# A change to a kernel

A Trainium2 kernel in raw Bass. Each change is traced through the code before it is run; then its result is given, and at the end why.

## The inputs

From the reference program:

~~~python
D_MODEL = 2048
BATCH = 1
SEQ = 256
DEPTH = 1
N_MIXERS = 2
HEAD_DIM = 128
GDN_QK_HEADS = D_MODEL // HEAD_DIM
GDN_V_HEADS = 2 * GDN_QK_HEADS
GDN_CONV = 4
GDN_CHUNK = 64
GDN_DQK = GDN_QK_HEADS * HEAD_DIM
GDN_DV = GDN_V_HEADS * HEAD_DIM
GDN_CONV_CH = 2 * GDN_DQK + GDN_DV
GDN_IN = GDN_CONV_CH + GDN_DV + 2 * GDN_V_HEADS
NSA_Q_HEADS = D_MODEL // HEAD_DIM
NSA_KV_HEADS = NSA_Q_HEADS // 4
NSA_GROUP = NSA_Q_HEADS // NSA_KV_HEADS
N_BRANCH = 3
CMP_LEN = 32
CMP_STRIDE = 16
SLC_LEN = 64
SLC_TOP = 16
WINDOW = 512
NSA_QBLOCK = 64
NSA_DQ = NSA_Q_HEADS * HEAD_DIM
NSA_DKV = NSA_KV_HEADS * HEAD_DIM
NSA_IN = NSA_DQ + 6 * NSA_DKV + NSA_Q_HEADS * N_BRANCH
_FF_RAW = -(-8 * D_MODEL // 3)
D_FF = -(-_FF_RAW // 256) * 256
ROPE_THETA = 10000.0
POS_OFFSET_MAX = 32768
LN_EPS = 1e-5
NORM_EPS = 1e-6
ALPHA_DN = (2 * DEPTH) ** 0.25
BETA_DN = (8 * DEPTH) ** -0.25
CHUNK = 64
CONV_WIDTH = D_MODEL
CONV_K = 3
SSM_WIDTH = D_MODEL // 2
SSM_GROUP = 16
SSM_STATE = 64
def setup_inputs(seed=0):
    out = dict(first_inputs(seed))
    for name, value in second_inputs(seed + 1).items():
        if name != "x":
            out[name + "_2"] = value
    return out
def setup_inputs(seed=0):
    import zlib
    import numpy as np
    out = dict(_drawn_inputs(seed))
    spreads = {}
    factors = {'mod_b': 4.884,
     'ln_b': 3.617,
     'gdn_norm_w': 3.353,
     'norm_g_2': 5.887,
     'a_re_2': 64.0,
     'a_im_2': 64.0,
     'log_dt_2': 64.0,
     'b_re_2': 64.0,
     'b_im_2': 64.0,
     'c_re_2': 64.0,
     'c_im_2': 64.0,
     'b_glu_2': 200.0,
     'final_g_2': 22.039,
     'd_skip_2': 4.817,
     'w_glu_2': 7.005,
     'w_out_b_2': 4.262}
    for name, (base, spread) in spreads.items():
        noise = np.random.default_rng([zlib.crc32(name.encode()), seed]).standard_normal(out[name].shape)
        drawn = base * np.exp(spread * noise) if base else spread * noise
        out[name] = __import__('jax').numpy.asarray(drawn.astype(out[name].dtype))
    for name, factor in factors.items():
        out[name] = (out[name] * factor).astype(out[name].dtype)
    return out
~~~

## The kernel

This version passes the check below. Parts that the changes do not touch are left out, as marked.

~~~python
import math
from contextlib import ExitStack
import concourse.bass as bass
import concourse.mybir as mybir
F32 = mybir.dt.float32
F32R = mybir.dt.float32r
ALU = mybir.AluOpType
ACT = mybir.ActivationFunctionType
P = 128
T = 256
TT = T // P
D = 2048
KD = D // P
NH = 32
NQK = 16
NIT = NQK // 2
VH = 4
GQ, GK, GV, GZ, GB, GA = 0, 2048, 4096, 8192, 12288, 12320
FF = 5632
KF = FF // P
PAIRS = 32
ALPHA = 2.0 ** 0.25
LN_EPS = 1e-5
EPS = 1e-6
LEVELS = (2, 4, 8, 16, 32)
BIG = -1.0e30
V_MODB, V_C, V_FG = 0, 96, 112
V_LNG, V_LNB, V_NG, V_CW2 = 128, 160, 192, 208
V_CW = 256
V_NW, V_BGLU, V_DSK = 512, 513, 521
V_ROWS = (128, 128, 128, 128, 17)
def order(*names):
    return {n: i + 1 for i, n in enumerate(names)}
PEO = order("ssq", "rows", "vtok", "gram", "ktok", "t2", "x2", "tx2", "u2", "x4", "tx4", "u4", "x8",
            "tx8", "u8", "x16", "tx16", "u16", "x32", "tx32", "u32", "x64", "ux64", "v0", "s", "o0", "r",
            "qs", "v1", "o1", "mod", "otr")
VO = order("scal", "qkn", "dt", "lt", "u2", "at", *[f"{a}{s}" for s in LEVELS for a in ("x", "t")],
# ... lines 38 to 44 stand in the diff
N_GDN = NCH * (NIT + 1)
RING = 3
PAUSE = (1, 4)
CK_FF = 40
CK_FB = CK_FF + 16
CK_FD = CK_FB + 24 * (KF // 4 - 1)
CK_HYB = CK_FD + 8
CK_MIX = CK_HYB + 32
CK_GA = CK_MIX + 128
CK_GLU = CK_GA + 8
CK_TAIL = CK_GLU + 8
CK_LAST = CK_TAIL + 3 * 28
CK_O = CK_LAST + 20
CK_END = CK_O + 32
AHEAD = 3
W_GDN = 128 * (NIT + 1)
def out_chunk(t):
    if t < 8:
        return t // 4, 12 + t % 4, t % 4 == 3
    return 2 + (t - 8) // 16, (t - 8) % 16, (t - 8) % 16 == 15
FIRST = [(g, 2 * c + i) for c in range(4) for g in range(3) for i in range(2)]
def chunk_of(g, n):
# ... lines 67 to 79 left out
def build(nc, A, out):
    ctx = ExitStack()
    with ctx:
        def sb(name, shape, dt=F32):
            return ctx.enter_context(nc.sbuf_tensor(name, shape, dt))
        def sem(name):
            return ctx.enter_context(nc.semaphore(name))
# ... lines 87 to 124 left out
        pend = take(8, T)
        zpend = take(VH, T)
        qk = take(4, T)
# ... lines 128 to 133 left out
        sqb = Xb.rearrange("p a b -> p (a b)")
# ... lines 135 to 146 left out
        rowm = take(2, VH, P)
# ... lines 148 to 246 left out
        glu = take(8, T)
        gat = take(4, T)
        assert at[0] <= ya_at
        at[0] = gb_at
        gbt = take(4, T)
        mt = glu[:, 0:4, :]
        fg_row = xT[:].rearrange("p k t -> p (k t)")[:, 0:D]
        def halves(bank):
            return bank[:].rearrange("p (t n) -> p t n", t=TT)
        pg = [ctx.enter_context(nc.psum_tensor(f"pg{i}", [P, 1024], F32)) for i in range(2)]
        pd = [ctx.enter_context(nc.psum_tensor(f"pd{i}", [P, 1024], F32)) for i in range(2)]
        s_vec = sem("s_vec")
        s_x = sem("s_x")
        s_res = sem("s_res")
        s_wba = sem("s_wba")
        s_w = [sem(f"s_w{i}") for i in range(4)]
        s_mod = [sem(f"s_mod{i}") for i in range(4)]
        s_mw = [sem(f"s_mw{i}") for i in range(2)]
        s_hi = sem("s_hi")
        s_low = sem("s_low")
        s_pk = sem("s_pk")
        s_mt = sem("s_mt")
# ... lines 269 to 274 stand in the diff
        s_pe = sem("s_pe")
        s_v = sem("s_v")
        s_a = sem("s_a")
        s_g = sem("s_g")
        s_cst = sem("s_cst")
        s_p0 = sem("s_p0")
        s_a0 = sem("s_a0")
        s_v0 = sem("s_v0")
        s_vv, s_aa, s_gg = sem("s_vv"), sem("s_aa"), sem("s_gg")
        s_ev = sem("s_ev")
        s_hg = sem("s_hg")
        s_mv = sem("s_mv")
        s_rs = sem("s_rs")
        s_xn = sem("s_xn")
        s_tr = sem("s_tr")
        s_hx = sem("s_hx")
        s_hn = sem("s_hn")
        s_x2 = sem("s_x2")
        s_sq = sem("s_sq")
        s_bc = sem("s_bc")
        s_bd = sem("s_bd")
        s_be = sem("s_be")
        s_fin = sem("s_fin")
        s_sg = sem("s_sg")
        s_hc = sem("s_hc")
        s_lc = sem("s_lc")
        s_ck = sem("s_ck")
        s_oh = sem("s_oh")
        s_os = sem("s_os")
        s_hm = sem("s_hm")
        s_dn = sem("s_dn")
        s_raw = sem("s_raw")
        s_craw = [sem(f"s_craw{i}") for i in range(2)]
        s_braw = sem("s_braw")
        s_pp = sem("s_pp")
        s_ap = sem("s_ap")
        s_vx = sem("s_vx")
        s_vp = sem("s_vp")
        s_uz = sem("s_uz")
        s_cg = sem("s_cg")
        s_vo = sem("s_vo")
        s_tp = sem("s_tp")
        s_bg = sem("s_bg")
        s_za = sem("s_za")
        s_ya = sem("s_ya")
        s_cur = sem("s_cur")
        s_tab = sem("s_tab")
        s_xp = sem("s_xp")
        s_h = sem("s_h")
        s_yp = sem("s_yp")
        s_yt = sem("s_yt")
        s_gate = sem("s_gate")
        s_gel = sem("s_gel")
        s_glu = sem("s_glu")
# ... lines 329 to 339 left out
            def link(ins):
                n[0] += 1
                ins.then_inc(own, 1)
                eng.wait_ge(own, n[0])
# ... lines 344 to 359 left out
        def _(sp):
            def mod_load(t):
                if t >= 4:
                    sp.wait_ge(s_acc, t - 3)
                k, ch = 4 * (t % 4), MOD_SEQ[t // 4]
                sp.dma_start(wm[t % 4], mod_w[:, k:k + 4, ch * 512:(ch + 1) * 512]).then_inc(s_mod[t % 4], 16)
            with nc.allow_non_contiguous_dma("small vectors"):
# ... lines 367 to 383 left out
                vrow(V_NW, A["gdn_norm_w"])
                vrow(V_BGLU, one(A["b_glu_2"][0]))
                vrow(V_DSK, A["d_skip_2"][0].rearrange("(r a) c -> r (a c)", r=8))
                assert len(rows) == N_VEC
                for dst, src in rows:
                    sp.dma_start(dst, src).then_inc(s_vec, 16)
                for t in range(4):
                    mod_load(t)
                sp.dma_start(xtok, A["x"][0].rearrange("(t p) n -> p t n", p=P)).then_inc(s_x, 16)
                sp.dma_start(wba.rearrange("p (k n) -> p k n", k=KD), w_in[:, :, GB:GB + 64]).then_inc(s_wba, 16)
                sp.dma_start(alog[0:NH, 0:1], A["gdn_a_log"].rearrange("a h -> h a")).then_inc(s_wba, 16)
                sp.dma_start(alog[0:NH, 1:2], A["gdn_dt_bias"].rearrange("a h -> h a")).then_inc(s_wba, 16)
            def gdn_load(g, c):
                sp.wait_ge(s_low, g * NCH + (c + 1))
                grp, kp = chunk_of(g, c)
                dst, k = wraw[c % 4], slice(2 * kp, 2 * kp + 2)
                if grp == 0:
                    sp.dma_start(dst[:, :, 0:256], w_in[:, k, bass.ds(g * 256 + GQ, 256)]).then_inc(s_w[c % 4], 16)
                    sp.dma_start(dst[:, :, 256:512], w_in[:, k, bass.ds(g * 256 + GK, 256)]).then_inc(s_w[c % 4], 16)
                else:
                    sp.dma_start(dst, w_in[:, k, bass.ds(g * 512 + (GV if grp == 1 else GZ), 512)]).then_inc(s_w[c % 4], 16)
            for n in range(4):
# ... lines 406 to 422 stand in the diff
                    gdn_load(j + 1, c)
            for c in range(NCH):
                sp.wait_ge(s_low, NIT * NCH + (c + 1))
                g, k = c // 12, slice(2 * (c % 12), 2 * (c % 12) + 2)
                for i in range(2 if c < 8 else 1):
                    n = 256 if c < 8 else 512
                    col = 512 * g + 256 * i
                    sp.dma_start(wraw[c % 4][:, :, 256 * i:256 * i + n], w_out[:, k, col:col + n])\
                        .then_inc(s_w[c % 4], 16)
            def load(j, per, c, src):
                if isinstance(j, int) and c < 4:
                    sp.wait_ge(s_low, N_GDN + c + 1)
                sp.wait_ge(s_lc, j * per + (c + 1))
                sp.dma_start(wraw[c % 4], src).then_inc(s_w[c % 4], 16)
            def loads(j, per, c, w, first, n, cols=0):
                for t in range(n):
                    src = w[:, 2 * t:2 * t + 2, first:]
                    load(j, per, c + t, src[:, :, bass.ds(cols, 512)])
            def down_loads(j, per, c, k):
                for n in range(4):
                    for t in range(2):
                        load(j, per, c + 2 * n + t, w_down[:, bass.ds(k * 4 + 2 * t, 2), n * 512:(n + 1) * 512])
# ... lines 445 to 479 left out
        def _(pool):
            link, restart = chain(pool, s_gg)
            def mod_load(base, t):
                pool.wait_ge(s_acc, base + (t - 1))
                k = t % 4
                pool.dma_start(mw[t % 2], mod_w[:, 4 * k:4 * k + 4, bass.ds(base * 128 + (t // 4) * 512, 512)])\
                    .then_inc(s_mw[t % 2], 16)
            def low(g, c):
                pool.wait_ge(s_hi, g * NCH + (c + 1))
                nc.gpsimd.tensor_tensor(wl[c % RING][:], wraw[c % 4], wh[c % RING][:].bitcast(F32), ALU.subtract)\
                    .then_inc(s_low, 1)
            nc.gpsimd.memset(ones[:], 1.0).then_inc(s_cst, 1)
            for c, v in enumerate((EPS, LN_EPS, LN_QSCALE, 1.0)):
                nc.gpsimd.memset(cst[:, c:c + 1], v).then_inc(s_cst, 1)
            link(nc.gpsimd.memset(ident[:], 0.0))
            nc.gpsimd.affine_select(out=ident[:], in_=ident[:], compare_op=ALU.not_equal, fill=1.0, base=0,
                                    pattern=[[-1, P]], channel_multiplier=1).then_inc(s_cst, 1)
            link(nc.gpsimd.memset(mneg[:], 0.0))
            nc.gpsimd.affine_select(out=mneg[:], in_=mneg[:], compare_op=ALU.is_ge, fill=BIG, base=0,
                                    pattern=[[1, P]], channel_multiplier=-1).then_inc(s_cst, 1)
            for s, m in [(1, m1t)] + list(msk.items()):
                link(nc.gpsimd.memset(m[:], 0.0))
                nb = P // (2 * s)
                half = m[:].rearrange("p (b two s) -> p b two s", two=2, s=s)
                v = half[:, :, 1, :] if s == 1 else half[:, :, 0, :]
                lo, hi = (0, 0) if s == 1 else (s, 2 * s - 1)
                link(nc.gpsimd.memset(v, 1.0))
                link(nc.gpsimd.affine_select(out=v, in_=v, compare_op=ALU.is_ge, fill=0.0, base=-lo,
                                             pattern=[[-2 * s, nb], [0, s]], channel_multiplier=1))
                nc.gpsimd.affine_select(out=v, in_=v, compare_op=ALU.is_ge, fill=0.0, base=hi,
# ... lines 510 to 527 stand in the diff
                        mod_load(it * 8 + 32, t // 2 - 1)
                if not o_low:
                    for t in range(RING):
                        low(it + 2, t)
            def o_low(i):
                pool.wait_ge(s_oh, i + 1)
                k = slice(4 * i, 4 * i + 4)
                flat4 = lambda x: x.rearrange("p a b -> p (a b)")
                nc.gpsimd.tensor_tensor(flat4(o_s[1][:, k, :]), flat4(oT[:, k, :]), flat4(o_s[0][:, k, :]).bitcast(F32),
                                        ALU.subtract).then_inc(s_os, 1)
            gcT = gx[:, 3, :]
            pool.sem_inc(s_low, 4)
            for t in range(NCH):
                low(0, t)
            for t in range(RING):
                low(1, t)
            pool.wait_ge(s_p0, 13)
            pool.wait_ge(s_v0, V0["tok"])
            with pool.Fori(0, NIT - 1) as j:
                batch(j)
            batch(NIT - 1, o_low)
            restart()
            pool.wait_ge(s_v, NIT * len(VO))
# ... lines 551 to 570 left out
            def tables(j, q):
# ... lines 572 to 583 left out
                tt(c, c, ta, ALU.subtract)
# ... lines 585 to 611 left out
        def _(pe):
# ... lines 613 to 642 left out
            def gchunk(g, c):
                first_g = isinstance(g, int) and g == 0
                grp, kp = chunk_of(g, c)
                if c == 0 and not first_g:
                    pe.wait_ge(s_zo, g)
                    pe.wait_ge(s_cd, g * 2 - 1)
                if c == 8 and not first_g:
                    pe.wait_ge(s_cd, g * 2)
                if c == 16 and not first_g:
                    pe.wait_ge(s_cd, g * 2 + 1)
                pe.wait_ge(s_low, g * NCH + (c + 5))
                bank, first, last = pg[grp % 2], kp == 0, kp == 7
                if first_g and grp == 2:
                    bank = pd[1]
                for n in range(4):
                    for k in range(2):
                        for i, (w, x) in enumerate(((wh, 0), (wh, 1), (wl, 0))):
                            m = nc.tensor.matmul(bank[:, n * T:(n + 1) * T], w[c % RING][:, k, n * P:(n + 1) * P],
                                                 h_s[x][:, 2 * kp + k, :], skip_group_check=True,
                                                 start=(first and k == 0 and i == 0 and n % 2 == 0),
                                                 stop=(last and k == 1 and i == 2))
                m.then_inc(s_pk, 1)
            def ochunk(c):
                if c == 0:
                    pe.wait_ge(s_zo, NIT)
                if c == 12:
                    pe.wait_ge(s_cd, NIT * 2)
                pe.wait_ge(s_low, NIT * NCH + (c + 5))
                g, kp = c // 12, c % 12
                if c < 12:
                    pe.wait_ge(s_os, kp // 2 + 1)
                for h in range(TT):
                    for k in range(2):
                        for i, (x, w) in enumerate(((0, wh), (0, wl), (1, wh))):
                            m = nc.tensor.matmul(halves(pg[g])[:, h, :], o_s[x][:, 2 * kp + k, h * P:(h + 1) * P],
                                                 w[c % RING][:, k, :], skip_group_check=True,
                                                 start=(kp == 0 and k == 0 and i == 0), stop=False)
                m.then_inc(s_pk, 1)
            def gate_sums(c):
                for w in range(2):
                    for k in range(4 * c, 4 * c + 4):
                        for i, (a, x) in enumerate(((0, 0), (0, 1), (1, 0))):
                            m = nc.tensor.matmul(pd[0][:, 512 + w * T:512 + (w + 1) * T],
                                                 wb[a][:, k * 64 + w * NH:k * 64 + w * NH + P], h_s[x][:, k, :],
                                                 start=(k == 0 and i == 0 and w == 0), stop=(k == KD - 1 and i == 2),
                                                 skip_group_check=True)
                return m
            mod_sums(0)
            mod_sums(1)
            pe.wait_ge(s_wb2, 1)
            for c in range(4):
                pe.wait_ge(s_h3, c + 1)
                if c < 3:
                    mod_sums(2 * c + 2)
                m = gate_sums(c)
                if c == 3:
# ... lines 699 to 710 left out
            def delta(it):
                bp, bv, ba, bg = it * len(PEO), it * len(VO), it * len(AO), it * len(GO)
                def V(name): pe.wait_ge(s_v, bv + VO[name])
                def Ac(name): pe.wait_ge(s_a, ba + AO0 + AO[name])
                pe.wait_ge(s_g, bg + GO["sq"])
                pe.wait_ge(s_v, bv)
                for n in range(2):
                    m = nc.tensor.matmul(pd[0][:, n * 512:(n + 1) * 512], ones[:], sqb[:, n * 512:(n + 1) * 512],
                                         start=True, stop=True)
                m.then_inc(s_pe, 1)
                pe.wait_ge(s_g, bg + GO["rowm"])
                for n in range(2):
                    m = nc.tensor.matmul(pd[1][:, n * 512:(n + 1) * 512], ones[0:NH, :],
                                         rowm[0:NH, n].rearrange("p a b -> p (a b)"), start=True, stop=True)
# ... lines 725 to 734 left out
                for w in range(2):
                    for c in range(TT):
                        for h in range(2):
                            m = nc.tensor.matmul(pd[0][:, w * 512 + (c * 2 + h) * P:w * 512 + (c * 2 + h + 1) * P],
                                                 qk[:, 2 + h, c * P:(c + 1) * P],
                                                 qk[:, (2 if w == 0 else 0) + h, c * P:(c + 1) * P],
# ... lines 741 to 743 left out
                for h in range(2):
                    m = tr(pd[1][:, h * P:(h + 1) * P], qk[:, 2 + h, 0:P])
# ... lines 746 to 805 left out
                for h in range(VH):
                    m = nc.tensor.matmul(pd[1][:, h * P:(h + 1) * P], qk[:, 2 + h // 2, P:T], Sb[:, h, :],
                                         start=True, stop=True)
                m.then_inc(s_pe, 1)
                for h in range(VH):
                    m = nc.tensor.matmul(pd[1][:, 512 + h * P:512 + (h + 1) * P], qk[:, h // 2, P:T], Sb[:, h, :],
# ... lines 812 to 828 left out
                pe.wait_ge(s_acc, it * 8 + 40)
# ... lines 830 to 840 left out
            def beside(steps, project):
                next(steps)
                for c in range(1, NCH):
# ... lines 844 to 849 left out
            with pe.Fori(0, NIT - 2) as j:
                beside(delta(j), lambda c: gchunk(j + 1, c))
                gchunk(j + 2, 0)
            beside(delta(NIT - 2), lambda c: gchunk(NIT - 1, c))
            ochunk(0)
            beside(delta(NIT - 1), ochunk)
# ... lines 856 to 870 left out
                    for k in range(2):
                        for i, (x, w) in enumerate(((0, wh), (0, wl), (1, wh))):
                            m = nc.tensor.matmul(halves(bank)[:, h, :], act[x][:, k0 + k, h * P:(h + 1) * P],
                                                 w[s][:, k, :], skip_group_check=True,
                                                 start=(first and k == 0 and i == 0),
                                                 stop=(last and k == 1 and i == 2))
                m.then_inc(s_ck, 1)
            def tgroup(j, per, c, bank, act, n, need=None):
                for t in range(n):
                    if need:
                        need(t)
                    tchunk(j, per, c + t, bank, act, 2 * t, t == 0, t == n - 1)
            def row_of(bank, col):
                for k in range(8):
                    m = nc.tensor.matmul(bank[:, k * P:(k + 1) * P], modt[:, col + k:col + k + 1].broadcast_to([P, P]),
                                         ident[:], start=(k % 4 == 0), stop=(k % 4 == 3), skip_group_check=True)
                return m
            def group(j, per, c, bank, act, n, need=None, k0=0):
                for t in range(n):
                    if need:
                        need(t)
                    chunk(j, per, c + t, bank, act, k0 + 2 * t, t == 0, t == n - 1)
            for t in range(CK_FF):
                g, k, last = out_chunk(t)
                if t < 8:
                    pe.wait_ge(s_os, k // 2 + 1)
                elif t == 8:
                    pe.wait_ge(s_ev, 1)
                elif t == 24:
                    pe.wait_ge(s_ev, 2)
                tchunk(0, 0, t, pg[g % 2], o_s, 2 * k, g >= 2 and k == 0, last)
                if t == 4:
                    pe.wait_ge(s_v, NIT * len(VO))
                    for i in range(2):
                        m = row_of(pd[i], 2 * KD + 8 * i)
                    m.then_inc(s_pp, 1)
                if t == 15:
                    pe.wait_ge(s_ap, 1)
                    pe.wait_ge(s_raw, 48)
                    pe.wait_ge(s_craw[1], 128)
                    pe.wait_ge(s_vx, 1)
                    for c in range(3):
                        m = tr(pd[0][:, c * PAIRS:(c + 1) * PAIRS], araw[0:PAIRS, c, :])
                    m.then_inc(s_pp, 1)
                    for c in range(8):
                        m = tr(pd[1][:, c * P:(c + 1) * P], craw[1][:, c, :])
                    m.then_inc(s_pp, 1)
                if t == 19:
                    pe.wait_ge(s_craw[0], 128)
                    pe.wait_ge(s_ap, 2)
                    for c in range(8):
# ... lines 922 to 948 left out
            def down(j, per, c, it):
                pe.wait_ge(s_hg, it + 1)
                for n in range(4):
                    pe.wait_ge(s_dn, it * 4 + (n + 1))
# ... lines 953 to 1032 left out
        def _(act):
# ... lines 1034 to 1040 left out
            a(condt[:], vc[:, V_C:V_C + KD], ACT.Silu).then_inc(s_a0, 1)
# ... lines 1042 to 1047 left out
            def gh(g, c):
                act.wait_ge(s_w[c % 4], g * 128 + gdn_bytes(g, c))
                act.wait_ge(s_pk, g * NCH + (c + 1))
# ... lines 1051 to 1063 left out
                link(a(bT[0:NH], aT[0:NH], ACT.Abs))
                nc.scalar.preload_act_table_set("natural_log_exp_and_others")
                link(a(bT[0:NH], bT[0:NH], ACT.Exp, scale=-1.0))
                a(bT[0:NH], bT[0:NH], ACT.Ln, bias=cst[0:NH, 3:4]).then_inc(s_a0, 1)
                a(alog[0:NH, 2:3], alog[0:NH, 0:1], ACT.Exp).then_inc(s_a0, 1)
            def gate_tokens():
                act.wait_ge(s_p0, 15)
                act.wait_ge(s_v0, V0["gc"])
                a(tk[:, 0:4, :].rearrange("p a b -> p (a b)"), pd[0][:, 512:512 + 4 * NH], ACT.Copy).then_inc(s_a0, 1)
                a(tk[:, 4, :], pd[0][:, 512 + NH:512 + 2 * NH], ACT.Exp).then_inc(s_a0, 1)
                a(tk[:, 6, :], pd[0][:, 512 + 4 * NH:512 + 5 * NH], ACT.Exp).then_inc(s_a0, 1)
            def tap(g, grp):
                if isinstance(g, int) and g == 0:
                    act.wait_ge(s_pk, 20 + 2 * grp + RING)
                else:
                    act.wait_ge(s_pk, g * NCH + (8 * (grp + 1) + RING))
                for n in range(4):
                    a(pend[:, grp * 4 + n, :], pg[grp][:, n * T:(n + 1) * T], ACT.Copy,
                      scale=cwc[:, 3, grp * 4 + n:grp * 4 + n + 1]).then_inc(s_cv, 1)
            def z_out(g):
                act.wait_ge(s_pk, g * NCH + (NCH + RING))
                a(zpend.rearrange("p a b -> p (a b)"), (pd[1] if isinstance(g, int) and g == 0 else pg[0])[:], ACT.Copy)\
# ... lines 1086 to 1092 stand in the diff
                a(zT.rearrange("p a b -> p (a b)"), zpend.rearrange("p a b -> p (a b)"), ACT.Silu).then_inc(s_a, 1)
            def delta(it):
                bp, bv = it * len(PEO), it * len(VO)
                def PEw(name): act.wait_ge(s_pe, bp + PEO[name])
                def V(name): act.wait_ge(s_v, bv + VO[name])
                def squares(n0):
                    for n in range(n0, n0 + VH):
                        link(a(Xb[:, n, :], ob[:, n, :], ACT.Square, accum_out=ssq[:, n:n + 1]))
                restart()
                nc.scalar.preload_act_table_set("natural_log_exp_and_others")
                PEw("ssq")
                link(a(rnb, pd[0][:], ACT.Ln, bias=cst[:, 0:1]))
                link(a(rnb[:, 0:512], rnb[:, 0:512], ACT.Exp, scale=-0.5, bias=cst[:, 2:3]))
                a(rnb[:, 512:1024], rnb[:, 512:1024], ACT.Exp, scale=-0.5).then_inc(s_a, 1)
                V("dt")
                a(dTb.rearrange("p a b -> p (a b)"), dTb.rearrange("p a b -> p (a b)"), ACT.Exp).then_inc(s_a, 1)
                yield
                PEw("vtok")
                a(vtok.rearrange("p a b -> p (a b)"), pd[0][:], ACT.Copy).then_inc(s_a, 1)
                yield
                PEw("ktok")
                for h in range(VH):
                    m = a(kg0[:, h, :], pd[1][:, (h // 2) * P:(h // 2 + 1) * P], ACT.Copy, scale=tkc[:, 6, h:h + 1])
                m.then_inc(s_a, 1)
                yield
                PEw("t2")
                a(Tb.rearrange("p a b -> p (a b)"), pd[1][:], ACT.Copy).then_inc(s_a, 1)
                yield
                par = 0
                for s in LEVELS:
                    PEw(f"u{s}")
                    a(Ub.rearrange("p a b -> p (a b)"), pd[par][:], ACT.Copy).then_inc(s_a, 1)
# ... lines 1125 to 1129 left out
                m.then_inc(s_a, 1)
                yield
                PEw("s")
                a(Sb.rearrange("p a b -> p (a b)"), pd[0][:, 0:512], ACT.Copy).then_inc(s_a, 1)
# ... lines 1134 to 1137 left out
                m.then_inc(s_a, 1)
# ... lines 1139 to 1144 left out
                m.then_inc(s_a, 1)
                yield
                V("o1")
                squares(VH)
                link(a(rstd, ssq, ACT.Ln, scale=1.0 / P, bias=cst[:, 0:1]))
                a(rstd, rstd, ACT.Exp, scale=-0.5).then_inc(s_a, 1)
                yield
            STEP_AT = (1, 3, 4, 6, 9, 11, 13, 15, 17, 19, 20, 21, 22, 23)
            act.wait_ge(s_v0, V0["cw"])
            gate_logs()
            gh(0, 21)
            gh(0, 22)
            tap(0, 0)
            gh(0, 23)
            tap(0, 1)
            gate_tokens()
            gh(1, 0)
            gh(1, 1)
            z_out(0)
            gh(1, 2)
            silus(0)
            silu_z(0)
# ... lines 1167 to 1172 stand in the diff
                        gh(j + 2, t - 22)
                    else:
                        act.wait_ge(s_pk, N_GDN + t - 21)
                        high(0, 0, t - 22)
                    if t == 8 and taps:
                        tap(j + 1, 0)
                    if t == 16 and taps:
# ... lines 1180 to 1187 stand in the diff
                z_out(j + 1)
                if more:
                    more()
                gh(j + 2, 2)
                silus(j + 1)
                act.wait_ge(s_v, j * len(VO) + VO["og"])
                silu_z(j + 1)
            fl = lambda x: x.rearrange("p a b -> p (a b)")
            def high(j, per, c):
                act.wait_ge(s_w[c % 4], j * (4 * per) + (W_GDN + 16 * (c // 4 + 1)))
                act.wait_ge(s_ck, j * per + (c + 1))
                a(wh[c % 4][:], wraw[c % 4], ACT.Copy).then_inc(s_hc, 1)
            def stream(j, per, c, n, events={}):
                for t in range(n):
                    if not (isinstance(j, int) and c + t + AHEAD >= CK_END):
                        high(j, per, c + t + AHEAD)
                    if t in events:
                        events[t]()
            def used(j, per, c):
                act.wait_ge(s_ck, j * per + (c + 5))
            def o_high(i):
                k = slice(4 * i, 4 * i + 4)
                a(fl(o_s[0][:, k, :]), fl(oT[:, k, :]), ACT.Copy).then_inc(s_oh, 1)
            with act.Fori(0, NIT - 2) as j:
# ... lines 1212 to 1218 stand in the diff
            act.wait_ge(s_v, NIT * len(VO))
            o_high(7)
            def ga1_out():
                act.wait_ge(s_pp, 1)
                a(ga1_row[:, 0:1024], pd[0][:], ACT.Copy, bias=1.0)
                a(ga1_row[:, 1024:D], pd[1][:], ACT.Copy, bias=1.0).then_inc(s_ap, 1)
            def prep0():
                act.wait_ge(s_pp, 2)
                a(fl(prm[:, 0:3, :]), pd[0][:, 0:3 * PAIRS], ACT.Copy).then_inc(s_ap, 1)
                act.wait_ge(s_pp, 3)
                a(BC[:, :, 3, :], pd[1][:].rearrange("p (t s) -> p t s", s=P), ACT.Copy, scale=-1.0).then_inc(s_ap, 1)
            def prep1():
                act.wait_ge(s_pp, 4)
                a(BC[:, :, 2, :], pd[0][:].rearrange("p (t s) -> p t s", s=P), ACT.Copy).then_inc(s_ap, 1)
            def prep2():
                act.wait_ge(s_vx, 2)
                a(prm[:, 8, :], prm[:, 7, :], ACT.Sin)
                a(prm[:, 9, :], prm[:, 7, :], ACT.Sin, scale=0.5).then_inc(s_ap, 1)
                nc.scalar.preload_act_table_set("natural_log_exp_and_others")
            def prep3():
                act.wait_ge(s_pp, 5)
# ... lines 1240 to 1266 left out
            def gates(j, per, c, it):
                used(j, per, c)
                if not isinstance(it, int):
                    act.wait_ge(s_hm, it)
                a(fl(sg), pg[0][:], ACT.Silu).then_inc(s_sg, 1)
# ... lines 1272 to 1291 left out
            def out_zb(j):
                used(j, 16, CK_HYB + 15)
                a(fl(zb[:, bass.ds(j * 4, 4), :]), pg[1][:], ACT.Silu).then_inc(s_uz, 1)
# ... lines 1295 to 1307 left out
            def out_za(j):
                used(j, 32, CK_MIX + 31)
                a(fl(szb), pg[1][:], ACT.Silu).then_inc(s_za, 1)
# ... lines 1311 to 1356 left out
        def _(dve):
# ... lines 1358 to 1378 left out
            def hidden_first(c):
# ... lines 1380 to 1393 left out
                v.tensor_tensor(l4, x4, h4.bitcast(F32), ALU.subtract).then_inc(s_h3, 1)
# ... lines 1395 to 1411 left out
            def gate_weights():
                dve.wait_ge(s_wb1, 1)
                v.tensor_tensor(wb[1][:, 0:1024], wba, wb[0][:, 0:1024].bitcast(F32), ALU.subtract)
                v.tensor_tensor(wb[1][:, 1024:NWB], wba[:, 0:96], wb[0][:, 1024:NWB].bitcast(F32), ALU.subtract)\
                    .then_inc(s_wb2, 1)
            for i in range(8):
# ... lines 1418 to 1422 left out
                elif i and i % 2 == 0:
# ... lines 1424 to 1429 left out
            def taps(g):
# ... lines 1431 to 1433 left out
            taps(0).then_inc(s_v0, 1)
# ... lines 1435 to 1446 left out
            def conv(g, grp):
                for sh in range(1, 4):
                    if sh == 1:
                        dve.wait_ge(s_cv, g * 8 + 4 * grp + 4)
                    for n in range(4):
                        tile = grp * 4 + n
                        m = stt(out=pend[:, tile, sh:T], in0=pg[grp][:, n * T:(n + 1) * T - sh],
                                scalar=cwc[:, 3 - sh, tile:tile + 1], in1=pend[:, tile, sh:T],
# ... lines 1455 to 1462 left out
            def delta(it, mods):
                bp, ba, bv = it * len(PEO), it * len(AO), it * len(VO)
                def PEw(name): dve.wait_ge(s_pe, bp + PEO[name])
                def Ac(name): dve.wait_ge(s_a, ba + AO0 + AO[name])
# ... lines 1467 to 1469 left out
                link(v.tensor_copy(tkc, tk[:, :, bass.ds(it * VH, VH)]))
                if mods:
                    done(taps(it + 1))
# ... lines 1473 to 1475 left out
                done(v.tensor_tensor(qk.rearrange("p a b -> p (a b)"), qk.rearrange("p a b -> p (a b)"), rnb, ALU.mult))
                PEw("rows")
                for c in range(TT):
                    for h in range(VH):
                        n = c * VH + h
                        m = stt(out=dTb[:, n, :], in0=pd[1][:, n * P:(n + 1) * P], scalar=tkc[:, c, h:h + 1], in1=mneg[:],
                                op0=ALU.subtract, op1=ALU.min)
# ... lines 1483 to 1494 left out
                done(v.tensor_tensor(Ub, bc_heads(ident), Ub, ALU.subtract))
# ... lines 1496 to 1503 left out
                for s in LEVELS:
# ... lines 1505 to 1509 left out
                    done(v.tensor_tensor(Tf, Tf, pd[par][:], ALU.subtract))
# ... lines 1511 to 1519 left out
                done(v.tensor_tensor(Uf, Uf, pd[0][:], ALU.subtract))
# ... lines 1521 to 1536 left out
            def columns(it):
                def PEw(name): dve.wait_ge(s_pe, it * len(PEO) + PEO[name])
                PEw("mod")
                v.tensor_tensor(modt[:, bass.ds(it * 8 + 32, 8)], pd[1][:, 0:8],
                                vc[:, bass.ds(it * 8 + V_MODB + 32, 8)], ALU.add).then_inc(s_v, 1)
            def finish(it):
                def PEw(name): dve.wait_ge(s_pe, it * len(PEO) + PEO[name])
                PEw("otr")
                dve.wait_ge(s_a, it * len(AO) + AO0)
                for c in range(TT):
                    m = stt(out=oT[:, bass.ds(it * VH, VH), c * P:(c + 1) * P],
# ... lines 1548 to 1558 left out
            with dve.Fori(0, NIT - 1) as j:
# ... lines 1560 to 1563 left out
                        first = conv(j + 1, 0)
                    if 4 <= t < 7:
                        next(first)
                    if t == 12:
                        second = conv(j + 1, 1)
                    if 12 <= t < 15:
                        next(second)
                    mods(j * 8 + 32, t)
                columns(j)
                finish(j)
            fl = lambda x: x.rearrange("p a b -> p (a b)")
            def low(j, per, c):
                dve.wait_ge(s_hc, j * per + (c + 1))
                v.tensor_tensor(wl[c % 4][:], wraw[c % 4], wh[c % 4][:].bitcast(F32), ALU.subtract).then_inc(s_lc, 1)
            def stream(j, per, c, n, events={}):
                for t in range(n):
                    if not (isinstance(j, int) and c + t + AHEAD >= CK_END):
                        low(j, per, c + t + AHEAD)
                    if t in events:
                        events[t]()
            def used(j, per, c):
                dve.wait_ge(s_ck, j * per + (c + 5))
            dve.sem_inc(s_lc, 4)
            dve.wait_ge(s_oh, 1)
            v.tensor_tensor(fl(o_s[1][:, 0:4, :]), fl(oT[:, 0:4, :]), fl(o_s[0][:, 0:4, :]).bitcast(F32),
                            ALU.subtract).then_inc(s_os, 1)
            steps = delta(NIT - 1, False)
            for t in range(17):
                next(steps, None)
                mods(NIT * 8 + 24, t)
            low(0, 0, 0)
            low(0, 0, 1)
            columns(NIT - 1)
            finish(NIT - 1)
            low(0, 0, 2)
            dve.wait_ge(s_oh, 8)
            v.tensor_tensor(fl(o_s[1][:, 28:32, :]), fl(oT[:, 28:32, :]), fl(o_s[0][:, 28:32, :]).bitcast(F32),
                            ALU.subtract).then_inc(s_os, 1)
            def factors():
                restart()
                lng, lnb = vc[:, V_LNG:V_LNG + KD], vc[:, V_LNB:V_LNB + KD]
                link(v.tensor_scalar(sc2p, modt[:, 4 * KD:5 * KD], 1.0, None, ALU.add))
                link(v.tensor_tensor(g1, lng, sc2p, ALU.mult))
                link(v.tensor_tensor(b1, lnb, sc2p, ALU.mult))
                link(v.tensor_tensor(b1, b1, modt[:, 3 * KD:4 * KD], ALU.add))
                restart()
            def wide(row, g):
                return row[:, 512 * g:512 * (g + 1)].unsqueeze(1).broadcast_to([P, TT, 512])
            def scaled(g, bank, row):
                link(v.tensor_tensor(halves(bank), halves(bank), wide(row, g), ALU.mult))
            def stats(g):
                for t in range(TT):
                    link(v.bn_stats(bst[:, t, g, :], res[:, t, 512 * g:512 * (g + 1)]))
            def mean_var():
                for t in range(TT):
                    m = v.bn_aggr(mv[:, t, :], bst[:, t].rearrange("p a b -> p (a b)"))
                m.then_inc(s_mv, 1)
            def parts(dst, k, src):
                link(v.tensor_copy(fl(dst[0][:, k, :]), fl(src)))
                return v.tensor_tensor(fl(dst[1][:, k, :]), fl(src), fl(dst[0][:, k, :]).bitcast(F32), ALU.subtract)
            def split_up(n, tmp):
                for c in range(4):
                    dve.wait_ge(s_hx, 4 * n + c + 1)
# ... lines 1627 to 1635 left out
            def exp(o, x):
                yield link(ts(tA, x, -104.0, 89.0, ALU.max, ALU.min))
                yield link(ts(tB, tA, 1.0 / math.log(2.0), MAGIC, ALU.mult, ALU.add))
                yield link(ts(tB, tB, MAGIC, None, ALU.subtract))
# ... lines 1640 to 1647 left out
            def angles():
# ... lines 1649 to 1654 left out
                yield link(ts(tB, tB, MAGIC, None, ALU.subtract))
# ... lines 1656 to 1659 left out
            def inputs():
# ... lines 1661 to 1677 left out
                yield link(tt(tC, tC, tD, ALU.subtract))
# ... lines 1679 to 1682 left out
                yield link(tt(bbar[0], bbar[0], bbar[1], ALU.subtract))
# ... lines 1684 to 1686 left out
            def powers():
                for er, ei in ((E1r, E1i), (E16r, E16i)):
# ... lines 1689 to 1691 left out
                    while n < 16:
# ... lines 1693 to 1696 left out
                        yield link(tt(er[:, :, n:2 * n], t0, t1, ALU.subtract))
# ... lines 1698 to 1703 left out
                        yield link(tt(cs, cs, tA, ALU.subtract))
# ... lines 1705 to 1711 left out
            def beside(t):
# ... lines 1713 to 1716 left out
                elif 16 <= t < 24:
                    advance(angle_steps, 7)
                elif t == 24:
                    advance(angle_steps, 1000)
                elif 25 <= t < 37:
                    advance(input_steps, 4)
                elif t == 37:
# ... lines 1724 to 1739 left out
            for c in range(4):
                for t in range(TT):
                    part = res[:, t, 512 * c:512 * (c + 1)]
                    m = v.tensor_scalar(part, part, mv[:, t, 0:1], rs[:, t:t + 1], ALU.subtract, ALU.mult)
# ... lines 1744 to 1752 left out
            def hidden(j, per, c, it):
                restart()
                used(j, per, c)
                dve.wait_ge(s_sg, it + 1)
                v.tensor_tensor(fl(hgt), fl(sg), pg[1][:], ALU.mult).then_inc(s_hm, 1)
                dve.wait_ge(s_hm, it + 1)
# ... lines 1759 to 1780 left out
            for t in range(TT):
                for i in range(2):
                    part, cut = res[:, t, 1024 * i:1024 * (i + 1)], slice(1024 * i, 1024 * (i + 1))
                    link(stt(out=part, in0=part, scalar=mv[:, t, 0:1], in1=g2_row[:, cut], op0=ALU.subtract,
# ... lines 1785 to 1798 left out
            def pair(j, q):
# ... lines 1800 to 1808 left out
                link(tt(p1[:, 1, :], p1[:, 1, :], p2[:, 0, :], ALU.subtract))
# ... lines 1810 to 1817 left out
                tt(h[:, 0, :], p1[:, 0, :], p2[:, 1, :], ALU.subtract)
# ... lines 1819 to 1832 left out
            def taps(j):
# ... lines 1834 to 1847 left out
            with dve.Fori(0, 4) as j:
                restart()
                stream(j, 32, CK_MIX, 32, {
                    **{4 * q + 1: (lambda q=q: pair(j, q)) for q in range(8)},
                    15: lambda: out_cg(j), 18: lambda: taps(j), 19: lambda: tile_out(j, 0), 24: lambda: out_bg(j),
# ... lines 1853 to 1863 left out
            def ya_low(c):
                dve.wait_ge(s_yah, c + 1)
                k = slice(4 * c, 4 * c + 4)
                v.tensor_tensor(fl(ya_s[1][:, k, :]), fl(yaT[:, k, :]), fl(ya_s[0][:, k, :]).bitcast(F32), ALU.subtract)\
# ... lines 1868 to 1921 left out
~~~

## The check

Each version is built for the chip and then run in the instruction-level simulator with its race detector on. The run must end, and the outputs must be finite and agree with the reference within bounds. A version can fail by a data race, a semaphore race, a deadlock, NaN or inf, wrong values, a read of memory that it has not written, or a refusal by the build. The simulator fills memory that was never written with NaN and refuses most reads of bytes that still belong to an earlier tile.

## Change 1, to the kernel above

~~~diff
--- before.py
+++ after.py
@@ -38,7 +38,7 @@
            "x64", "u64", "o0", "rhs1", "o1", "on", "modt", "og")
 AO = order("rn", "exp", "vtok", "kg", "t2", *[f"u{s}" for s in LEVELS], "v0", "s", "qs", "v1",
            "rstd", "qkv", "z")
-GO = order("sq", "rowm")
+GO = order("rowm", "sq")
 LN_QSCALE = -0.5 * math.log(128.0)
 N_VEC = 12
 NCH = 24
@@ -269,6 +269,7 @@
         s_h1, s_h2, s_h3 = sem("s_h1"), sem("s_h2"), sem("s_h3")
         s_wb1, s_wb2 = sem("s_wb1"), sem("s_wb2")
         s_cd = sem("s_cd")
+        s_qk = sem("s_qk")
         s_zo = sem("s_zo")
         s_cv = sem("s_cv")
         s_acc = sem("s_acc")
@@ -406,17 +407,11 @@
                 gdn_load(0, n)
             for t in range(4, 32):
                 mod_load(t)
-                c, i = t // 8, t % 8
-                if t == 7:
-                    gdn_load(0, 4)
-                    gdn_load(0, 5)
-                if c in (1, 2) and i in (3, 7):
-                    for n in range(3):
-                        gdn_load(0, 6 * c + 3 * (i // 4) + n)
-                if t == 27:
-                    gdn_load(0, 18)
-                    gdn_load(0, 19)
-            for n in range(20, NCH):
+                if t in (8, 9):
+                    gdn_load(0, t - 4)
+                if t >= 16 and t % 8 < 6:
+                    gdn_load(0, 6 * (t // 8) - 6 + t % 8)
+            for n in range(18, NCH):
                 gdn_load(0, n)
             with sp.Fori(0, NIT - 1) as j:
                 for c in range(NCH):
@@ -510,18 +505,20 @@
                                         pattern=[[2 * s, nb], [0, s]], channel_multiplier=-1).then_inc(s_cst, 1)
             def batch(it, o_low=None):
                 restart()
-                for t in range(2):
-                    mod_load(it * 8 + 32, t)
-                pool.wait_ge(s_a, it * len(AO) + 1)
-                nc.gpsimd.tensor_tensor(sqb, qk.rearrange("p a b -> p (a b)"), qk.rearrange("p a b -> p (a b)"),
-                                        ALU.mult).then_inc(s_g, 1)
                 rows = gcT[0:NH].rearrange("p (c t) -> p c t", c=TT).unsqueeze(2).broadcast_to([NH, TT, VH, P])
                 pick = ident[0:NH, bass.ds(it * VH, VH)].unsqueeze(1).unsqueeze(3).broadcast_to([NH, TT, VH, P])
                 nc.gpsimd.tensor_tensor(rowm[0:NH], rows, pick, ALU.mult).then_inc(s_g, 1)
+                pool.wait_ge(s_qk, it + 1)
+                nc.gpsimd.tensor_tensor(sqb, qk.rearrange("p a b -> p (a b)"), qk.rearrange("p a b -> p (a b)"),
+                                        ALU.mult).then_inc(s_g, 1)
+                if o_low:
+                    o_low(1)
+                for t in range(2):
+                    mod_load(it * 8 + 32, t)
                 for t in range(1, 22):
+                    if o_low and t < 6:
+                        o_low(t + 1)
                     low(it + 1, t + 2)
-                    if o_low and t < 7:
-                        o_low(t)
                     if t == 4:
                         mod_load(it * 8 + 32, 2)
                     if t >= 8 and t % 2 == 0 and t <= 16:
@@ -1086,7 +1083,7 @@
                     .then_inc(s_zo, 1)
             def silus(g):
                 act.wait_ge(s_cd, g * 2 + 2)
-                link(a(qk.rearrange("p a b -> p (a b)"), pend[:, 0:4, :].rearrange("p a b -> p (a b)"), ACT.Silu))
+                a(qk.rearrange("p a b -> p (a b)"), pend[:, 0:4, :].rearrange("p a b -> p (a b)"), ACT.Silu).then_inc(s_qk, 1)
                 a(vT.rearrange("p a b -> p (a b)"), pend[:, 4:8, :].rearrange("p a b -> p (a b)"), ACT.Silu).then_inc(s_a, 1)
             def silu_z(g):
                 act.wait_ge(s_zo, g + 1)
@@ -1167,6 +1164,8 @@
             def beside(j, taps=True):
                 steps = delta(j)
                 for t in range(1, 24):
+                    if t < 6 and not taps:
+                        o_high(t + 1)
                     if t < 22:
                         gh(j + 1, t + 2)
                     elif taps:
@@ -1180,8 +1179,6 @@
                         tap(j + 1, 1)
                     if t in STEP_AT:
                         next(steps)
-                    if t < 7 and not taps:
-                        o_high(t)
                 for _ in steps:
                     pass
             def turn(j, more=None):
@@ -1212,7 +1209,7 @@
                 beside(j)
                 turn(j)
             beside(NIT - 2)
-            turn(NIT - 2, lambda: o_high(0))
+            turn(NIT - 2, lambda: (o_high(0), o_high(1)))
             beside(NIT - 1, False)
             act.wait_ge(s_pk, N_GDN + 3)
             high(0, 0, 2)
~~~

### Trace

1. The hunks in order.
 - `GO`: `rowm` becomes 1 and `sq` becomes 2.
 - A new semaphore `s_qk`.
 - SP: the first-group loads `gdn_load(0, 4..23)` move among the `mod_load(t)` calls. This touches `wraw`, `s_w`, `s_mod`, and waits on `s_low` and `s_acc`.
 - Pool `batch`: `rowm` is written first, then `sqb` after `s_qk`, then `o_low(1)` in the last batch, then the two `mod_load`s. The other `o_low`s move ahead of `low` in the loop.
 - ACT `silus`: the `link` on the `qk` Silu becomes an `s_qk` increment.
 - ACT `beside`: `o_high(t + 1)` for t = 1..5 at the top of the body, and `o_high(t)` removed at the bottom.
 - ACT `turn(NIT - 2)`: `o_high(0)` and `o_high(1)`.

2. `GO` counts. Pool issues two `s_g` increments per batch, `rowm` then `sq`. PE waits `bg + GO["sq"]` = 2·it + 2 and later `bg + GO["rowm"]` = 2·it + 1. The first wait covers both. `len(GO)` stays 2. Closed.

3. `s_qk` counts. `silus(0)` raises it to 1. `turn(j)` for j = 0..5 calls `silus(j + 1)`, giving 2..7, and `turn(6)` gives 8. `batch(0)` waits 1, `batch(3)` waits 4, `batch(7)` waits 8. One producer, values match.

4. Does any reader of `qk` lose its order, now that ACT no longer waits for the `qk` Silu before it issues the `vT` Silu? Pool waits `s_qk` directly. The in-place multiply on DVE uses `rnb`, made by ACT after `PEw("ssq")`; PE's `ssq` follows `s_g`, which follows `s_qk`. The chain `s_qk` → Pool → PE → ACT → DVE holds if the DVE waits for `rn`; that wait falls in omitted lines, but the unchanged multiply needs it for `rnb` anyway. The next write of `pend` by ACT is `tap` at t = 8, after the `PEw("ssq")` step at t = 1. Closed by `PEw("ssq")`.

5. Can the early `rowm` write of `batch(it)` overtake PE's reads in `delta(it - 1)`? The previous batch ends with `low(it + 2, t)` in its own numbering, so `low(it + 1, 2)` for this one. That waits `s_hi` from `gh(it + 1, 2)`, which waits `s_pk` ≥ (it + 1)·24 + 3. With the ring head start of 3 implied by that formula, this means chunk 23 of group `it` is done, issued by PE after the `rows` matmuls of `delta(it - 1)`. The Trainium skill's TensorE page says matmuls start and complete in program order. Closed. For `batch(0)`, `gh(1, 2)` follows `gate_tokens()` and `z_out(0)` on ACT, and Pool waits `s_v0` for `tok`, so `gcT` is ready. Whether `rowm` shares bytes with an earlier buffer is in omitted allocation lines.

6. Do the delayed `mod_load`s deadlock? `mod_load(it*8+32, 1)` waits `s_acc` ≥ 8·it + 32, all sums of the previous batch. Pool now first waits `s_qk` ≥ it + 1, which needs `s_cd` ≥ 2·it + 2 from `conv(it, 1)` in DVE's trip it − 1. That trip precedes any use of this batch's modulation loads. Closed.

7. SP loads. New order: t = 8, 9 give chunks 4, 5; t = 16..21 give 12 − 6 + 0..5 = 6..11; t = 24..29 give 18 − 6 + 0..5 = 12..17; then 18..23. Every chunk appears once and in order. Chunk 11 now sits behind `mod_load(21)`, which waits `s_acc` ≥ 18; chunk 17 behind `mod_load(29)`, `s_acc` ≥ 26. Whether PE wants those chunks before making those sums is decided in the omitted lines after `if c == 3:`. Left open, without a finding.

8. `o_high` and `o_low` sets. ACT: 0, 1 in `turn(6)`, then 2..6 at t = 1..5, then 7 at the end. Pool: 1, then 2..6. DVE: 0 and 7, as before. `o_low(i)` waits `s_oh` ≥ i + 1, which ACT meets in order. No piece is lost.

9. `s_os` has two producers: DVE for pieces 0 and 7, Pool for 1..6. PE counts it: in `ochunk(c)`, `pe.wait_ge(s_os, kp // 2 + 1)`, so `ochunk(0)` waits `s_os` ≥ 1 and then reads `o_s[1][:, 0:2]`, which only DVE writes. Which increment can arrive first?

10. Before the change, Pool ran `low(8, 3)` and then `o_low(1)`. `low(8, 3)` waits `s_hi` from `gh(8, 3)`, which waits `s_pk` ≥ 8·24 + 4, that is, `ochunk(0)` complete. `ochunk(0)` had already passed `s_os` ≥ 1. So Pool's first increment always came after PE's first wait, and only DVE could meet it.

11. After the change, Pool in `batch(7)` runs `rowm`, `pool.wait_ge(s_qk, 8)`, `sqb`, then `o_low(1)`, before any `low(8, 3)`. `o_low(1)` needs only `s_oh` ≥ 2, and `turn(6)` supplies this through `(o_high(0), o_high(1))` without waiting on DVE's piece 0. `s_qk` = 8 comes from `silus(7)`, which waits `s_cd` ≥ 16, met by the second `conv` of DVE's trip j = 6, whose steps run at t = 12..14.

12. What does DVE still have to do after that `conv`? The rest of trip 6, `columns(6)`, `finish(6)` with its wait `PEw("otr")`, then `dve.sem_inc(s_lc, 4)`, `dve.wait_ge(s_oh, 1)`, and the subtraction into `o_s[1][:, 0:4, :]` that increments `s_os`. Nothing printed makes Pool wait for this subtraction, nor DVE wait for Pool's `o_low(1)`. ACT's wait on `og` comes after `silus(7)`, so it does not order Pool either.

13. Is PE itself held until DVE has finished? `ochunk(0)` waits `s_zo` ≥ 8 (`z_out(7)`), `s_low` ≥ 8·24 + 5 (with Pool's 4 head start, `low(8, 0)`), and `s_os` ≥ 1. `beside(delta(6), ...)` ends with PE's `otr`, which `finish(6)` consumes; PE does not wait for `finish(6)` before `ochunk(0)`. So PE can stand at `s_os` ≥ 1 while DVE and Pool increments are both pending, and Pool's alone satisfies it. PE then reads `o_s[1]` rows 0..1 before DVE has written them.

14. The other end of `s_os`: DVE's piece 7 waits `s_oh` ≥ 8, where `o_high(7)` follows ACT's `beside(7)` and its `gh(8, 23)`, behind many `low`s that follow `o_low(6)` on Pool. That end stays ordered.

15. Ranking. The wait `s_os` ≥ 1 in `ochunk(0)` can be met by either of two unordered increments, on Pool and DVE. This holds on every schedule as a lack of order. The unordered read of `o_s[1]` is its consequence. The SP reordering remains a lesser, unseen risk of deadlock. The forecast is a semaphore race on `s_os`.

Verdict before the run: it fails with a semaphore race (chance of passing: 7 in 100).

### Result

The version failed with a semaphore race.

~~~text
SemaphoreRace: Pool (I-1880) increments semaphore 158:s_os from 1 to 2 and is not ordered after PE (I-5036)'s wait for it >= 1, which can be met by DVE (I-14399) (incremented it to 1) and also by this update: on hardware the wait may pass after either.
~~~

## Trying a fix

Steps 9 to 13 found this fault. Pool (I-1880) is `o_low(1)`, which raises `s_os` from 1 to 2; DVE (I-14399) is piece 0, and PE (I-5036) waits in `ochunk(0)`. A repair can order Pool's first increment after DVE's.

~~~diff
--- before.py
+++ after.py
@@ -513,4 +513,5 @@
                                         ALU.mult).then_inc(s_g, 1)
                 if o_low:
+                    pool.wait_ge(s_os, 1)
                     o_low(1)
                 for t in range(2):
~~~

Pool's first increment of `s_os` now follows DVE's, the one that PE's wait for 1 counts; Pool's later ones follow in program order, and piece 7 stays last. DVE's piece 0 needs `finish(6)` and `s_oh` at 1, neither of which needs `batch(7)`, so no circle of waits appears. `o_low(1)` stays ahead of the modulation loads. The remaining risk is a later fault hidden by this stop, such as shared bytes in omitted allocations; it looks small. Chance of passing: 87 in 100.

The patched version passed the check.

The run confirms that the wait on `s_os` clears the reported race, and the check found no second fault behind it; the patched version was not run on a chip. That `finish(6)` needs nothing of `batch(7)` rested partly on left-out lines; the pass shows no deadlock in the simulator. It cures the fault: Pool's first increment now follows DVE's. It gives up the overlap of `o_low(1)` with DVE's piece 0, and the modulation loads behind it wait too. By the printed code, and not run, putting Pool's pieces back behind `low(it + 1, t + 2)` would also mend it, but takes back that part of the change. Moving `o_low(1)` alone would not do: `o_low(2)` also stands ahead of `low(8, 3)` and would then be the unordered increment.

## Why change 1 failed

An increment that a wait did not count is safe when it is ordered after the wait, or after the increments the wait counted. Before the change `low(8, 3)` gave the first order; the patch gives the second. On a chip PE could read piece 0 before DVE has written it, since the engines are ordered only by semaphores (Trainium skill, architecture page): harm.

The trace in hindsight. The forecast was right, and steps 9 to 13 decided it: two producers on `s_os`, the old gate through `low(8, 3)` and `gh(8, 3)`, and its loss.

Step 7 rested on left-out lines (which chunks PE wants between its modulation sums). The patch leaves those loads as they are and the patched version passed, so the deadlock doubt is settled for the simulator. Step 5's possible overlap of `rowm` with earlier bytes, and step 4's unseen DVE wait for `rn`, are likewise settled by that pass, for the simulator only.

To carry over. When a change moves an increment earlier on one engine, and another engine also increments that semaphore, check, for each wait that does not count the moved increment, that it is still ordered after that wait or after the increments that the wait counts.
